# A change to a kernel

A Trainium2 kernel in raw Bass. Each change is traced through the code before it is run; then its result is given, and at the end why.

## The inputs

From the reference program:

~~~python
D_MODEL = 2048
BATCH = 1
SEQ = 256
DEPTH = 1
CHUNK = 64
EPS = 1e-6
M_HEADS = 4
M_DV = 256
M_DQK = 128
M_WIDTH = M_HEADS * M_DV
M_QK_WIDTH = M_HEADS * M_DQK
C_WIDTH = 1024
C_GROUPS = 8
C_KERNEL = 3
D_FF = 5504
F_KERNEL = 3
SPLIT_SIZES = (M_QK_WIDTH, M_QK_WIDTH, M_WIDTH, M_WIDTH, M_HEADS, M_HEADS,
               C_WIDTH, C_WIDTH, C_WIDTH, D_MODEL, D_MODEL)
IN_WIDTH = sum(SPLIT_SIZES)
F_GATE_OFFSET = 2 * M_QK_WIDTH + 2 * M_WIDTH + M_HEADS
DEPTH_2 = 2
N_MIXERS = 2
NORM_EPS = 1e-6
GLA_HEADS = 4
GLA_QK = D_MODEL // 2
GLA_V = D_MODEL
GLA_DK = GLA_QK // GLA_HEADS
GLA_DV = GLA_V // GLA_HEADS
GLA_GATE_RANK = 16
GLA_GATE_TAU = 16.0
GLA_CHUNK = 64
GLA_IN = 2 * GLA_QK + 2 * GLA_V + GLA_GATE_RANK
MLA_HEADS = 16
MLA_Q_RANK = 512
MLA_KV_RANK = 512
MLA_NOPE = 128
MLA_ROPE = 64
MLA_V = 128
MLA_WIDTH = MLA_HEADS * MLA_V
MLA_IN = MLA_Q_RANK + MLA_KV_RANK + MLA_ROPE + MLA_WIDTH
ROPE_THETA = 10000.0
Q_BLOCK = 128
_drawn_inputs = setup_inputs
def setup_inputs(seed=0):
    out = dict(first_inputs(seed))
    for name, value in second_inputs(seed + 1).items():
        if name != "x":
            out[name + "_2"] = value
    return out
def setup_inputs(seed=0):
    import zlib
    import numpy as np
    out = dict(_drawn_inputs(seed))
    spreads = {}
    factors = {'mlstm_head_g': 4.639, 'norm_ffn_g': 2.7, 'ffn_conv_b': 2.699}
    for name, (base, spread) in spreads.items():
        noise = np.random.default_rng([zlib.crc32(name.encode()), seed]).standard_normal(out[name].shape)
        drawn = base * np.exp(spread * noise) if base else spread * noise
        out[name] = __import__('jax').numpy.asarray(drawn.astype(out[name].dtype))
    for name, factor in factors.items():
        out[name] = (out[name] * factor).astype(out[name].dtype)
    return out
~~~

## The kernel

This version passes the check below. Parts that the changes do not touch are left out, as marked.

~~~python
from contextlib import ExitStack
import concourse.bass as bass
from concourse import mybir
P = 128
T = 256
D = 2048
KT = D // P
CHUNK = 64
PI = 3.14159265358979
PI_INSIDE = 3.1415925
EPS = 1e-6
M_HEADS, M_DV, M_DQK = 4, 256, 128
C_TILES = 1024 // P
# ... lines 14 to 16 left out
A_HEADS, A_RANK, A_NOPE, A_ROPE, A_V = 16, 512, 128, 64, 128
A_TILES = A_RANK // P
# ... lines 19 to 21 left out
FREE = 1
# ... lines 23 to 46 left out
def program(nc, x_in, stream_in, params_in, v_bias_in, gk2_in, positions_in, out):
# ... lines 48 to 67 left out
    with ctx:
# ... lines 69 to 81 left out
        n_hi = sb("n_hi", [P, KT, T], fp32r)
        n_lo = sb("n_lo", [P, KT, T], fp32r)
        par = sb("par", [P, N_PARAMS])
        normed_at = -(-nc.sbuf_base // 32) * 32
        normed = sb("normed", [P, 4, T])
# ... lines 87 to 116 left out
        yc_hi = a.place("yc_hi", [P, C_TILES, T], fp32r)
        yc_lo = a.place("yc_lo", [P, C_TILES, T], fp32r)
        hm_hi = a.place("hm_hi", [P, C_TILES, T], fp32r)
# ... lines 120 to 138 left out
        sig_o = a.place("sig_o", [P, 2, T])
# ... lines 140 to 145 left out
        h_std = a.place("h_std", [P, T])
        h_rstd = a.place("h_rstd", [P, T])
        h_norm = a.place("h_norm", [P, 2, T])
        hm = a.place("hm", [P, 2, T])
# ... lines 150 to 152 left out
        cz = a.place("cz", [P, T])
# ... lines 154 to 227 left out
        c_hi = a.place("c_hi", [P, 2 * A_TILES, T], fp32r)
        c_lo = a.place("c_lo", [P, 2 * A_TILES, T], fp32r)
# ... lines 230 to 245 left out
        latent = a.place("latent", [P, 2 * A_TILES, T])
# ... lines 247 to 275 left out
        par_head = pcols("g_head").rearrange("p (h c) -> p h c", h=M_HEADS)
# ... lines 277 to 298 left out
        sigo_ready = sem("sigo_ready")
# ... lines 300 to 351 left out
        hstd_ready = sem("hstd_ready")
        hm_ready = used_sem("hm_ready")
        hmhi_ready = sem("hmhi_ready")
        hmlo_ready = used_sem("hmlo_ready")
        h_normed = sem("h_normed")
        ychi_ready = sem("ychi_ready")
        yclo_ready = used_sem("yclo_ready")
# ... lines 359 to 409 left out
        chi_ready = sem("chi_ready")
        c_ready = sem("c_ready")
# ... lines 412 to 434 left out
        class Chain:
# ... lines 436 to 452 left out
            def link(self, ins):
                self.step(ins)
                self.wait()
        NORM = {n: k for k, n in enumerate(["mix", "ffn", "pre0", "out", "post0", "pre1", "post1"])}
        STAT = {n: k for k, n in enumerate(["mix", "ffn", "out", "post0", "pre1", "post1"])}
        STAT["pre0"] = STAT["out"]
        POOLED = {n: k for k, n in enumerate(["ffn", "out", "post0", "post1"])}
        UNSCALED = {n: k for k, n in enumerate(["mix", "ffn", "pre0", "pre1"])}
# ... lines 461 to 467 stand in the diff
                sp.dma_start(x[:, 4 * g:4 * g + 4, :], x_in[:, 4 * g:4 * g + 4, :]).then_inc(x_loaded[g], 16)
            load_x(0)
# ... lines 470 to 478 left out
            sp.dma_start(v_bias[:, :, :].rearrange("p h v -> p (h v)"),
                         v_bias_in.to_broadcast([P, M_HEADS * M_DV])).then_inc(bias_loaded, 16)
# ... lines 481 to 489 left out
            latent_at = base["latent"][0][0] // 2
            with sp.Fori(2, latent_at // 2) as i:
# ... lines 492 to 499 left out
            with sp.Fori(latent_at // 2 + 2, mla_at // 2) as i:
                for c in range(2):
                    load(2 * i + c, c, 2 * i + c)
            with sp.Fori(0, A_HEADS // 4) as i:
# ... lines 504 to 514 left out
        def _(pe):
# ... lines 516 to 529 left out
            def feature_tile(name, i, j, b, use, hi, lo, wait_act=None, ready=(), unscaled=None, between=None,
                             within=None):
                o = bank(b, name, i, use)[:, 0:T]
                for n in range(2):
                    s = unit(name, i, j + n)
                    for c in range(8):
                        if wait_act is not None and c % 4 == 0:
                            four = wait_act * KT // 4 + 2 * n + c // 4 + 1
                            pe.wait_ge(act_ready, 3 * four)
                            pe.wait_ge(act_ready_dve, four)
                        if unscaled is not None:
                            pe.wait_ge(xlo_ready, UNSCALED[unscaled] * KT + 8 * n + c + 1)
                        if c % 4 == 0:
                            for signal, per in ready:
                                pe.wait_ge(signal, FREE + (8 * n + c + 4) // per)
                        if 8 * n + c == 12 and within is not None:
                            within()
                        last = tile(o, s, c, hi, lo, 8 * n + c, n + c == 0, 8 * n + c == KT - 1)
                    last.then_inc(unit_done, 1)
                    if n == 0 and between is not None:
                        between()
# ... lines 551 to 606 left out
            def decays(i):
                pe.wait_ge(rows_ready, 1)
                pe.wait_ge(h_ready, FREE + i)
                for t in range(2):
                    nc.tensor.matmul(att[2][:, t:t + 1], a_row[:, t * P:(t + 1) * P],
                                     ident[0:M_HEADS, bass.ds(i, 1)], start=True, stop=True)
                nc.tensor.matmul(att[1][:, :], ones[0:M_HEADS, :], mm_own[:, i, :], start=True, stop=True)\
# ... lines 614 to 636 left out
            feature_tile("mix", 0, 2, 0, 0, n_hi, n_lo)
            token_tiles("mix", 0, 4, 4, 4, M_DV, n_hi, n_lo, between=mix_sum)
# ... lines 639 to 642 left out
            last.then_inc(mcol_made, 1)
            feature_tile("mix", 0, 8, 1, 1, n_hi, n_lo)
            feature_tile("mix", 0, 10, 0, 1, n_hi, n_lo)
# ... lines 646 to 657 stand in the diff
                feature_tile("mix", i, 2, 0, 0, n_hi, n_lo)
                decays(i)
                token_tiles("mix", i, 4, 4, 4, M_DV, n_hi, n_lo)
                decay_scores(i)
                feature_tile("mix", i, 8, 1, 1, n_hi, n_lo)
                weighted_values(i)
                feature_tile("mix", i, 10, 0, 1, n_hi, n_lo)
                feature_tile("mix", i, 12, 1, 2, n_hi, n_lo)
                feature_tile("mix", i, 14, 0, 2, n_hi, n_lo)
                head_sum(i)
                feature_tile("mix", i, 16, 1, 3, n_hi, n_lo)
                feature_tile("mix", i, 18, 0, 3, n_hi, n_lo)
                feature_tile("mix", i, 20, 1, 4, n_hi, n_lo)
                feature_tile("mix", i, 22, 0, 4, n_hi, n_lo)
            with pe.Fori(0, KT // 2) as i:
                for m in range(2):
                    feature_tile("merge", i, 6 * m, 1, 2 * m, n_hi, n_lo)
                    feature_tile("merge", i, 6 * m + 2, 0, 2 * m, n_hi, n_lo)
                    for n, (hi, lo) in enumerate(((hm_hi, hm_lo), (yc_hi, yc_lo))):
                        if n == 0:
                            pe.wait_ge(hmlo_ready, FREE + M_HEADS)
                        else:
                            pe.wait_ge(yclo_ready, FREE + 2 * M_HEADS)
# ... lines 681 to 685 left out
            with pe.Fori(0, KT // 2) as i:
                for m in range(2):
                    feature_tile("wout", i, 2 * m, 1 - m, 0, mg_hi, mg_lo, ready=((mglo_ready, 1),))
            feature_tile("wup", 0, 0, 1, 0, n_hi, n_lo, unscaled="ffn", within=norm_sum_ffn)
            feature_tile("wup", 0, 2, 0, 0, n_hi, n_lo)
            def up(i):
                for m in range(2):
                    feature_tile("wup", i, 2 * m, 1 - m, 0, n_hi, n_lo)
# ... lines 694 to 729 left out
            def gla(i):
                first = isinstance(i, int)
# ... lines 732 to 783 left out
            def latent_sum(n):
                pe.wait_ge(lsq_added, A_TILES * (n + 1))
                if n:
                    pe.wait_ge(lstd_ready, 1)
                nc.tensor.matmul(att[3][:, 0:T], ones[:, :], l_sumsq[:, n, :], start=True, stop=True)\
                    .then_inc(lstat_ready, 1)
            latent_bank = (acc[0], acc[1], tok[0], tok[1], att[0], att[1], att[2], acc[1])
            def early_block(t, half, c):
                k = 8 * half + c
                s = unit("latent", None, 4 * half + t)
# ... lines 794 to 798 left out
            bank(0, "latent", None, 0)
            bank(1, "latent", None, 0)
            pe.wait_ge(tok_taken, FREE + 2 * count(3, "latent", None, 0))
# ... lines 802 to 808 left out
            def late_tile(t, between):
                for half in range(2):
                    s = unit("latent", None, 2 * t + half)
                    for c in range(8):
                        if (half, c) == (1, 4):
                            between()
# ... lines 815 to 819 left out
                split_sum(psum_hi, psum_lo).then_inc(stat_ready, 1)
            late_tile(4, lambda: None)
            late_tile(5, norm_sum_pre1)
# ... lines 823 to 830 stand in the diff
                pe.wait_ge(c_ready, k0 + A_TILES)
                o = bank(b, "mla", i, use)
                s = unit("mla", i, j)
                for c in range(8):
                    m, k = divmod(c, A_TILES)
                    last = tile(o[:, m * T:(m + 1) * T], s, c, c_hi, c_lo, k0 + k, k == 0,
                                k == A_TILES - 1)
# ... lines 838 to 862 left out
            with pe.Fori(0, A_HEADS // 4) as i:
# ... lines 864 to 866 left out
                for n in range(2):
                    pair_tile(i, 2 * n + 2, 1, n, 0).then_inc(unit_done, 1)
                    pair_tile(i, 2 * n + 3, 0, n + 1, A_TILES).then_inc(unit_done, 1)
# ... lines 870 to 897 left out
        def _(act):
            chain = Chain(act, act_step)
            def split(name, i, j):
                u, s, use = unit_of(name, i, j + RING)
                high(u, s, use)
            def high(u, s, use):
# ... lines 904 to 907 left out
                nc.scalar.activation(w_hi[:, s, :], raw[:, s, :], ACT.Copy).then_inc(hi_ready, 1)
# ... lines 909 to 923 left out
            nc.scalar.activation(ones_r[:, :], ones[:, :], ACT.Copy)
# ... lines 925 to 933 left out
            for k in range(KT):
                if k == 2:
                    act.wait_ge(first_loaded, 16)
                    nc.scalar.activation(w_hi[:, 0, :], raw[:, 0, :], ACT.Copy).then_inc(hi_ready, 1)
                if k == 6:
                    act.wait_ge(raw_ready[0], 16)
                    nc.scalar.activation(w_hi[:, 1, :], raw[:, 1, :], ACT.Copy).then_inc(hi_ready, 1)
# ... lines 941 to 948 left out
            def gate_rows():
# ... lines 950 to 952 left out
                chain.link(nc.scalar.activation(f_row[32:64, :], f_row[32:64, :], ACT.Identity,
                                                bias=pcols("b_gate")[32:64, :]))
                chain.link(nc.scalar.activation(f_abs[32:64, :], f_row[32:64, :], ACT.Abs))
# ... lines 956 to 961 stand in the diff
                for j in range(24):
                    if j == (12 if first else 5):
                        act.wait_ge(h_ready, FREE + i)
                        act.wait_ge(bcast_ready, i + 1)
                        nc.scalar.activation(a_col[:, :], att[2][:, 0:2], ACT.Copy).then_inc(a_col_ready, 1)
# ... lines 967 to 979 left out
                        nc.scalar.activation(h_sq[:, :, :], h[:, :, :], ACT.Square).then_inc(hsq_ready, 1)
                    if j == 16 + late:
# ... lines 982 to 991 stand in the diff
                        nc.scalar.activation(yc_hi[:, 2 * i + n, :], cz[:, :], ACT.Copy)\
                            .then_inc(ychi_ready, 1)
                    split("mix", i, j)
                    if first and j == 0:
                        act.wait_ge(msum_added, 5)
                        nc.scalar.activation(msum_hi[:, :], squares_all[:, 0, :], ACT.Copy)\
                            .then_inc(msumhi_ready, 1)
                    if first and j == 3:
                        norm_std("mix")
                    if first and j == 6:
                        gate_rows()
                    if first and j == 7:
                        gate_logs_of_rows()
                    if j == (7 if first else 1):
# ... lines 1006 to 1008 left out
                    if j == (7 if first else 3):
# ... lines 1010 to 1012 left out
                    if j in (9, 11):
                        n = (j - 9) // 2
                        taken(act, 1 - n, "mix", i, 1)
                        nc.scalar.activation(sig_o[:, n, :], sig_o[:, n, :], ACT.Sigmoid,
                                             bias=par_mix[:, i, 2 + n:3 + n]).then_inc(sigo_ready, 1)
# ... lines 1018 to 1021 left out
                                             bias=par_mix[:, i, 4 + 3 * n:5 + 3 * n]).then_inc(cc_ready, 1)
            mix(0)
# ... lines 1024 to 1029 stand in the diff
                for j in range(12):
                    m, jj = divmod(j, 6)
                    if jj == 5:
                        act.wait_ge(merged_ready, FREE + 2 * i + m + 1)
                        nc.scalar.activation(mg_hi[:, 2 * i + m, :], merged[:, :], ACT.Copy)\
# ... lines 1035 to 1046 left out
            def residual_squares(name, n, per, scale, gain=None):
                def body(i, last):
                    for j in range(per):
                        if j in (per // 2 - 1, per - 1):
# ... lines 1051 to 1056 left out
                            if last and j == per - 1 and n == "ffn":
                                act.wait_ge(sq_added, FREE + KT * (POOLED[n] + 1))
                                nc.scalar.activation(fsum_hi[:, :], sumsq[:, :], ACT.Copy)\
# ... lines 1060 to 1062 left out
                with act.Fori(0, KT // 2 - 1) as i:
# ... lines 1064 to 1071 left out
            def up_high(i):
                act.wait_ge(fact_ready, FREE + i + 1)
                nc.scalar.activation(f_hi[:, i, :], f_act[:, :], ACT.Copy).then_inc(fhi_ready, 1)
# ... lines 1075 to 1118 left out
            def gla(i):
                for j in range(24):
# ... lines 1121 to 1142 left out
                    if j == 20:
                        act.wait_ge(osum_ready, i + 1)
                        act.wait_ge(osumlo_ready, FREE + i)
                        nc.scalar.activation(osum_hi[:, :], o_sum[:, :], ACT.Copy).then_inc(osumhi_ready, 1)
# ... lines 1147 to 1164 left out
            with act.Fori(1, G_HEADS) as i:
                gla(i)
            def mixer_output(name, n, gain, to, flip):
# ... lines 1168 to 1183 left out
                with act.Fori(0, KT // 2 - 1) as i:
# ... lines 1185 to 1195 left out
            def new_squares(q):
                for k in piece(q):
                    nc.scalar.activation(squares_all[:, k, :], x[:, k, :], ACT.Square)\
# ... lines 1199 to 1206 stand in the diff
            def latent_std(n):
                act.wait_ge(lstat_ready, n + 1)
                nc.scalar.activation(l_std[:, n, :], att[3][:, 0:T], ACT.Sqrt, bias=eps,
                                     scale=1.0 / A_RANK).then_inc(lstd_ready, 1)
            def latent_high(n):
                for k in range(A_TILES * n, A_TILES * (n + 1)):
                    act.wait_ge(cnormed_ready, k + 1)
                    nc.scalar.activation(c_hi[:, k, :], normed[:, k % 4, :], ACT.Copy)\
                        .then_inc(chi_ready, 1)
            def latent_square(k):
                act.wait_ge(latent_ready, k + 1)
                if k >= 2:
                    act.wait_ge(lsq_added, k - 1)
                nc.scalar.activation(l_square[:, k % 2, :], latent[:, k, :], ACT.Square)\
                    .then_inc(lsquare_ready, 1)
            for j in (4, 5, 6, 7):
                split("latent", None, j)
            act.wait_ge(total_ready, 1)
            nc.scalar.activation(psum_hi[:, :], squares_all[:, 0, :], ACT.Copy).then_inc(psumhi_ready, 1)
# ... lines 1226 to 1249 stand in the diff
                        n = j // 2 - 1
                        unit_is_done("mla", i, j)
                        nc.scalar.activation(qn[:, 2 * n:2 * n + 2, :], acc[1][:, :], ACT.Copy)\
                            .then_inc(acc_taken[1], 1)
                    if j == 0:
                        unit_is_done("mla", i, j)
                        act.wait_ge(qrope_ready, FREE + 8 * i)
                        nc.scalar.activation(q_r[:, :, :], acc[0][:, :], ACT.Copy)\
                            .then_inc(acc_taken[0], 1)
                    if j == 7:
                        unit_is_done("mla", i, j)
                        for t in range(2):
                            nc.scalar.activation(va[:, t, :], tok[t][:, :], ACT.Copy).then_inc(tok_taken, 1)
# ... lines 1263 to 1270 left out
                    if j in (10, 14):
                        for n in range((j - 10) // 2, (j - 10) // 2 + 2):
                            act.wait_ge(ptp_ready, 4 * i + n + 1)
                            nc.scalar.activation(probs_t[:, n % 2, :], att[n % 2][:, 0:3 * P], ACT.Copy)\
# ... lines 1275 to 1281 left out
                    if j in (13, 15):
                        for n in range(j - 13, j - 11):
                            act.wait_ge(aout_ready, FREE + 4 * i + n + 1)
                            nc.scalar.activation(mo_hi[:, 4 * i + n, :], a_out[:, n, :], ACT.Copy)\
# ... lines 1286 to 1289 left out
        def _(dve):
            chain = Chain(dve, dve_step)
            def split(name, i, j):
                u, s, _ = unit_of(name, i, j + RING)
                rest(u, s)
            def rest(u, s):
                dve.wait_ge(hi_ready, u + 1)
                nc.vector.tensor_tensor(w_lo[:, s, :], raw[:, s, :], w_hi[:, s, :].bitcast(fp32),
                                        ALU.subtract).then_inc(lo_ready, 1)
            def unit_is_done(name, i, j):
                dve.wait_ge(unit_done, unit_of(name, i, j)[0] + 1)
            def norm_rstd(n):
                dve.wait_ge(std_ready, NORM[n] + 1)
                nc.vector.reciprocal(rstd[:, :], std[:, :]).then_inc(rstd_ready, 1)
                dve.wait_ge(rstd_ready, NORM[n] + 1)
            dve.wait_ge(loaded, 16)
            def first_low(k):
                dve.wait_ge(xhi_ready, k + 1)
                nc.vector.scalar_tensor_tensor(
                    out=n_lo[:, k, :], in0=x[:, k, :], scalar=pcols("g_mix")[:, k:k + 1],
                    in1=n_hi[:, k, :].bitcast(fp32), op0=ALU.mult, op1=ALU.subtract).then_inc(xlo_ready, 1)
# ... lines 1311 to 1337 left out
            def gate_sums_of_logs():
# ... lines 1339 to 1350 left out
                chain.link(nc.vector.tensor_tensor(mm_row[:, 1, :], mm_row[:, 0, :], b_row[:, :], ALU.add))
                dve.wait_ge(const_ready, 4)
                for hd in range(M_HEADS):
                    last = nc.vector.tensor_scalar(mm_own[:, hd, :],
                                                   mm_row[:, :, :].rearrange("h a t -> h (a t)"),
                                                   ident[0:M_HEADS, hd:hd + 1], None, ALU.mult)
                last.then_inc(rows_ready, 1)
            def angles(part):
                if part == 0:
                    dve.wait_ge(pos_loaded, 16)
                    chain.link(nc.vector.tensor_scalar(ang[:, :], pos_i[:, :], pcols("inv_freq"), None, ALU.mult))
                    chain.link(nc.vector.tensor_scalar(turns_i[:, :], ang[:, :], 0.15915494309189535, None,
                                                       ALU.mult))
                    chain.link(nc.vector.tensor_copy(turns[:, :], turns_i[:, :]))
                elif part == 1:
                    source = ang[:, :]
                    for piece_of_turn in (6.28125, 0.0019340515136718750, 1.2556659146e-06):
                        chain.link(nc.vector.scalar_tensor_tensor(
# ... lines 1369 to 1371 left out
                    chain.link(nc.vector.tensor_scalar(red[:, 1, :], red[:, 0, :], 1.5707963267948966, None,
                                                       ALU.add))
                elif part < 4:
                    compare, edge, turn = ((ALU.is_gt, PI, -2 * PI), (ALU.is_lt, -PI, 2 * PI))[part - 2]
                    chain.link(nc.vector.tensor_scalar(wrap[:, :, :], red[:, :, :], edge, turn, compare,
                                                       ALU.mult))
                    chain.link(nc.vector.tensor_tensor(red[:, :, :], red[:, :, :], wrap[:, :, :], ALU.add))
# ... lines 1379 to 1383 left out
                    out=vm[:, t, :], in0=tok[t][:, 0:M_DV], scalar=rcol[:, t:t + 1], in1=v_bias[:, i, :],
                    op0=ALU.mult, op1=ALU.add).then_inc(tok_taken, 1)
# ... lines 1386 to 1391 stand in the diff
                for j in range(24):
                    if first and j == 1:
# ... lines 1394 to 1397 left out
                        nc.vector.tensor_tensor(msum_lo[:, :], squares_all[:, 0, :],
                                                msum_hi[:, :].bitcast(fp32), ALU.subtract)\
                            .then_inc(msumlo_ready, 1)
                    if first and j == 4:
                        norm_rstd("mix")
                        gate_rows()
                    if j == (4 if first else 1):
                        scaled_out("mix", i, 1, 1, qT[:, :])
                    if j == (5 if first else 3):
                        scaled_out("mix", i, 3, 0, kT[:, :])
                    if j == 7:
                        unit_is_done("mix", i, j)
                        if first:
# ... lines 1411 to 1415 left out
                        if first:
                            values(i, 1)
                    if j == (12 if first else 8):
                        dve.wait_ge(scores_ready, i + 1)
                        dve.wait_ge(mdecay_ready, i + 1)
                        chain.link(nc.vector.scalar_tensor_tensor(
# ... lines 1422 to 1424 left out
                        if not first:
# ... lines 1426 to 1432 left out
                    if j in (9, 11):
                        n = (j - 9) // 2
                        dve.wait_ge(hm_ready, FREE + 2 * i)
                        scaled_out("mix", i, j, 1 - n, sig_o[:, n, :])
                    if j == 10 + late:
                        dve.wait_ge(den_ready, i + 1)
                        chain.link(nc.vector.tensor_tensor(den[:, :], den_abs[:, :], floor[:, :],
                                                           ALU.max))
                        chain.link(nc.vector.reciprocal(rden[:, :], den[:, :]))
                        for v in range(2):
                            ins = nc.vector.tensor_tensor(h[:, v, :], att[1][:, v * T:(v + 1) * T],
                                                          rden[:, :], ALU.mult)
                            if v == 0:
                                chain.link(ins)
# ... lines 1447 to 1451 left out
                    if j in (15, 21):
# ... lines 1453 to 1456 left out
                        chain.link(nc.vector.scalar_tensor_tensor(
                            out=cu[:, :], in0=cu[:, :], scalar=par_mix[:, i, 5 + 3 * n:6 + 3 * n],
                            in1=cc[:, :], op0=ALU.add, op1=ALU.mult))
                        chain.link(nc.vector.tensor_scalar(cy[:, :], cu[:, :],
                                                           par_conv[:, i, 3 * n + 2:3 * n + 3], None,
                                                           ALU.mult))
                        for back, w in ((1, 1), (2, 0)):
                            chain.link(nc.vector.scalar_tensor_tensor(
# ... lines 1465 to 1467 left out
                    if j == 17 or j == 23:
                        n = (j - 17) // 6
                        dve.wait_ge(yclo_ready, FREE + 2 * i + n)
                        scaled_out("mix", i, j, 1 - n, cz[:, :])
                        taken(dve, 1 - n, "mix", i, 3 + n)
# ... lines 1473 to 1495 stand in the diff
                chain.done(M_HEADS - 1)
            with dve.Fori(0, KT // 2) as i:
# ... lines 1498 to 1515 left out
            def unscaled_low(n, i, m, scale):
                at = UNSCALED[n] * KT
                dve.wait_ge(xhi_ready, 2 * i + (at + m + 1))
                nc.vector.scalar_tensor_tensor(
                    out=n_lo[:, 2 * i + m, :], in0=x[:, 2 * i + m, :], scalar=scale[:, i, m:m + 1],
                    in1=n_hi[:, 2 * i + m, :].bitcast(fp32), op0=ALU.mult, op1=ALU.subtract)\
# ... lines 1522 to 1609 left out
            def gla(i):
                first = isinstance(i, int)
# ... lines 1612 to 1619 left out
                for j in range(24):
# ... lines 1621 to 1645 left out
                    if j == (1 if first else 0):
                        dve.wait_ge(gcum_ready, 1 if first else G_HEADS)
                        dve.wait_ge(decays_ready, FREE + 3 * i)
                        b = gcum[:, i, :, :].rearrange("p a (c t) -> p (a c) t", t=CHUNK)
                        nc.vector.tensor_tensor(
                            to_end[:, :, :].rearrange("p a (c t) -> p (a c) t", t=CHUNK),
                            b[:, :, CHUNK - 1:CHUNK].to_broadcast([P, 2 * T // CHUNK, CHUNK]), b,
                            ALU.subtract).then_inc(to_end_ready, 1)
# ... lines 1654 to 1690 left out
                    if j == 20:
                        dve.wait_ge(osumhi_ready, i + 1)
                        nc.vector.tensor_tensor(osum_lo[:, :], o_sum[:, :], osum_hi[:, :].bitcast(fp32),
                                                ALU.subtract).then_inc(osumlo_ready, 1)
# ... lines 1695 to 1708 left out
                    if first and j == 3:
                        dve.wait_ge(std_ready, NORM["out"] + 1)
                        nc.vector.reciprocal(out_rstd[:, :], std[:, :]).then_inc(rstd_ready, 1)
# ... lines 1712 to 1742 left out
            with dve.Fori(0, KT // 2 - 1) as i:
# ... lines 1744 to 1752 left out
            def scaled(q):
                tiles = slice(piece(q)[0], piece(q)[-1] + 1)
                at = q % 2 if q < 2 else 2 * (q % 2)
                to = normed[:, at:at + len(piece(q)), :]
# ... lines 1757 to 1764 left out
            def new_low(q):
                for k in piece(q):
                    dve.wait_ge(xhi_ready, UNSCALED["pre1"] * KT + k + 1)
                    nc.vector.scalar_tensor_tensor(
                        out=n_lo[:, k, :], in0=x[:, k, :], scalar=pcols("g_pre1")[:, k:k + 1],
                        in1=n_hi[:, k, :].bitcast(fp32), op0=ALU.mult, op1=ALU.subtract)\
                        .then_inc(xlo_ready, 1)
            for q in range(PIECES):
                tiles, part = scaled(q)
                if q >= 2:
                    new_low(q - 1)
                new_x(q, tiles, part)
                if q == 1:
# ... lines 1778 to 1784 stand in the diff
                dve.wait_ge(lstd_ready, n + 1)
                chain.link(nc.vector.reciprocal(l_rstd[:, n, :], l_std[:, n, :]))
                for k in range(A_TILES * n, A_TILES * (n + 1)):
                    if k >= 4:
                        dve.wait_ge(c_ready, k - 3)
                    nc.vector.scalar_tensor_tensor(
# ... lines 1791 to 1796 stand in the diff
                                               squares_all[:, wide:2 * wide, :], ALU.add)
            def evicted(k):
                unit_is_done("latent", None, 4 + k if k < 4 else 2 * k + 1)
                b = (acc[0], acc[1], tok[0], tok[1], att[0], att[1], att[2], acc[1])[k]
                nc.vector.tensor_tensor(latent[:, k, :], b[:, 0:T], rstd[:, :], ALU.mult)\
                    .then_inc(latent_ready, 1)
            split("latent", None, 4)
            split("latent", None, 5)
            dve.wait_ge(squares_ready, KT // 4 + KT)
            total_step(0, 8).then_inc(total_step_done, 1)
            split("latent", None, 6)
            total_step(1, 4).then_inc(total_step_done, 1)
            total_step(2, 2).then_inc(total_step_done, 1)
            split("latent", None, 7)
            total_step(3, 1).then_inc(total_ready, 1)
            dve.wait_ge(psumhi_ready, 1)
            nc.vector.tensor_tensor(psum_lo[:, :], squares_all[:, 0, :], psum_hi[:, :].bitcast(fp32),
                                    ALU.subtract).then_inc(psumlo_ready, 1)
            for j in (8, 9, 10):
                split("latent", None, j)
            norm_rstd("pre1")
            for k in range(5):
                evicted(k)
            split("latent", None, 11)
            evicted(5)
# ... lines 1822 to 1840 stand in the diff
                nc.vector.tensor_tensor(to[at:at + HALF, :], rope_t[rows, 0, :], rope_t[rows, 1, :],
                                        ALU.subtract).then_inc(ready, 1)
                nc.vector.tensor_tensor(to[at + HALF:at + A_ROPE, :], rope_t[rows, 2, :],
                                        rope_t[rows, 3, :], ALU.add).then_inc(ready, 1)
            taken(dve, 0, "krope", None, 0)
            taken(dve, 1, "krope", None, 0)
# ... lines 1847 to 1855 left out
            with dve.Fori(0, A_HEADS // 4) as i:
                chain.loop(i, 2 + 4 * 2)
                for j in range(16):
# ... lines 1859 to 1875 left out
                    if j in (6, 12):
                        first = 2 * (j // 12)
# ... lines 1878 to 1916 left out
        def _(pool):
            chain = Chain(pool, pool_step)
            gp = nc.gpsimd
            def add_squares(n, with_gain=False):
# ... lines 1921 to 1925 left out
                chain.link(gp.memset(sumsq[:, :], 0.0))
                def add(i, m):
                    pool.wait_ge(sq_ready, 2 * i + (k * KT + m + 1))
                    pool.wait_ge(sq_added, FREE + 2 * i + (k * KT + m))
                    ins = gp.tensor_tensor(sumsq[:, :], sumsq[:, :], square[:, m, :], ALU.add)
                    if with_gain:
                        ins = gp.tensor_tensor(sumsq_g[:, :], sumsq_g[:, :], square_g[:, m, :], ALU.add)
                    ins.then_inc(sq_added, 1)
                direct = n in ("post0", "post1")
                with pool.Fori(0, KT // 2 - direct) as i:
# ... lines 1936 to 1941 left out
            def add_scaled():
                def four(g):
                    pool.wait_ge(scaled_ready, 2 * g + 1)
                    tiles = bass.ds(4 * g, 2)
                    gp.tensor_tensor(x[:, tiles, :], x[:, tiles, :], normed[:, 0:2, :], ALU.add)\
                        .then_inc(x_added_pool, 1)
                with pool.Fori(0, KT // 8) as pair:
# ... lines 1949 to 1958 left out
            chain.wait()
            gp.affine_select(out=ident[:, :], in_=ident[:, :], compare_op=ALU.not_equal, fill=1.0, base=0,
                             pattern=[[-1, P]], channel_multiplier=1).then_inc(const_ready, 1)
            gp.affine_select(out=future[:, :], in_=future[:, :], compare_op=ALU.is_gt, fill=0.0, base=0,
                             pattern=[[-1, P]], channel_multiplier=1).then_inc(const_ready, 1)
            with pool.Fori(0, M_HEADS) as i:
                pool.wait_ge(hsq_ready, i + 1)
                gp.tensor_tensor(h_sum[:, :], h_sq[:, 0, :], h_sq[:, 1, :], ALU.add).then_inc(hsum_ready, 1)
                pool.wait_ge(hmhi_ready, i + 1)
                gp.tensor_tensor(hm_lo[:, bass.ds(2 * i, 2), :], hm[:, :, :],
                                 hm_hi[:, bass.ds(2 * i, 2), :].bitcast(fp32), ALU.subtract)\
                    .then_inc(hmlo_ready, 1)
                for n in range(2):
                    pool.wait_ge(ychi_ready, 2 * i + n + 1)
                    gp.tensor_tensor(yc_lo[:, 2 * i + n, :], cz[:, :],
                                     yc_hi[:, 2 * i + n, :].bitcast(fp32), ALU.subtract)\
                        .then_inc(yclo_ready, 1)
            with pool.Fori(0, KT // 2) as i:
                for m in range(2):
                    taken(pool, 1, "merge", i, 2 * m + 1)
                    taken(pool, 0, "merge", i, 2 * m + 1)
                    pool.wait_ge(mglo_ready, FREE + 2 * i + m)
# ... lines 1981 to 1983 left out
                    gp.tensor_tensor(mg_lo[:, 2 * i + m, :], merged[:, :],
                                     mg_hi[:, 2 * i + m, :].bitcast(fp32), ALU.subtract)\
                        .then_inc(mglo_ready, 1)
            add_squares("ffn")
            with pool.Fori(0, F_TILES) as i:
                pool.wait_ge(fhi_ready, i + 1)
                gp.tensor_tensor(f_lo[:, i, :], f_act[:, :], f_hi[:, i, :].bitcast(fp32), ALU.subtract)\
# ... lines 1991 to 2001 left out
            with pool.Fori(0, G_HEADS) as i:
# ... lines 2003 to 2009 left out
                chain.link(gp.tensor_tensor(o_sum2[:, :, :], o_sq[:, 0:2, :], o_sq[:, 2:4, :], ALU.add))
# ... lines 2011 to 2013 left out
                gp.tensor_tensor(og_lo[:, bass.ds(4 * i, 2), :], o_norm[:, 0:2, :],
                                 og_hi[:, bass.ds(4 * i, 2), :].bitcast(fp32), ALU.subtract)\
                    .then_inc(oglo_ready, 1)
# ... lines 2017 to 2027 stand in the diff
            chain.wait()
            for b in (0, 2):
# ... lines 2030 to 2033 left out
            for k in range(2 * A_TILES):
                pool.wait_ge(lsquare_ready, k + 1)
                if k:
                    pool.wait_ge(lsq_added, k)
# ... lines 2038 to 2045 stand in the diff
                taken(pool, 0, "mla", i, 0)
                pool.wait_ge(qrope_ready, FREE + 8 * i)
# ... lines 2048 to 2060 left out
                for n in range(4):
                    pool.wait_ge(mohi_ready, 4 * i + n + 1)
                    gp.tensor_tensor(mo_lo[:, 4 * i + n, :], a_out[:, n, :],
                                     mo_hi[:, 4 * i + n, :].bitcast(fp32), ALU.subtract)\
# ... lines 2065 to 2068 left out
def kernel(**inputs):
# ... lines 2070 to 2074 left out
    ins = {n: nc.dram_tensor(n, v.shape, mybir.dt.from_np(v.dtype), kind="ExternalInput").ap()
# ... lines 2076 to 2195 left out
~~~

## The check

Each version is built for the chip and then run in the instruction-level simulator with its race detector on. The run must end, and the outputs must be finite and agree with the reference within bounds. A version can fail by a data race, a semaphore race, a deadlock, NaN or inf, wrong values, a read of memory that it has not written, or a refusal by the build. The simulator fills memory that was never written with NaN and refuses most reads of bytes that still belong to an earlier tile.

## Change 1, to the kernel above

~~~diff
--- before.py
+++ after.py
@@ -461,7 +461,7 @@
         def piece(q):
             return (q,) if q < 2 else (2 * q - 2, 2 * q - 1)
         PIECES = KT // 2 + 1
-        LATE = 4
+        LATE = 6
         @block.sync
         def _(sp):
             def load_x(g):
@@ -646,12 +646,12 @@
             decays(0)
             decay_scores(0)
             feature_tile("mix", 0, 12, 1, 2, n_hi, n_lo)
+            feature_tile("mix", 0, 14, 0, 2, n_hi, n_lo)
             weighted_values(0)
-            feature_tile("mix", 0, 14, 0, 2, n_hi, n_lo)
             feature_tile("mix", 0, 16, 1, 3, n_hi, n_lo)
             feature_tile("mix", 0, 18, 0, 3, n_hi, n_lo)
+            feature_tile("mix", 0, 20, 1, 4, n_hi, n_lo)
             head_sum(0)
-            feature_tile("mix", 0, 20, 1, 4, n_hi, n_lo)
             feature_tile("mix", 0, 22, 0, 4, n_hi, n_lo)
             with pe.Fori(1, M_HEADS) as i:
                 feature_tile("mix", i, 0, 1, 0, n_hi, n_lo)
@@ -823,8 +823,7 @@
             late_tile(6, lambda: None)
             pe.wait_ge(latent_ready, 2)
             late_tile(7, lambda: latent_sum(0))
-            feature_tile("krope", None, 0, 0, 0, n_hi, n_lo)
-            latent_sum(1)
+            feature_tile("krope", None, 0, 0, 0, n_hi, n_lo, between=lambda: latent_sum(1))
             pe.wait_ge(latent_ready, 2 * A_TILES)
             feature_tile("krope", None, 2, 1, 0, n_hi, n_lo)
             def pair_tile(i, j, b, use, k0):
@@ -956,6 +955,10 @@
             def gate_logs_of_rows():
                 chain.link(nc.scalar.activation(f_exp[32:64, :], f_abs[32:64, :], ACT.Exp, scale=-1.0))
                 nc.scalar.activation(f_log[32:64, :], f_exp[32:64, :], ACT.Ln, bias=1.0).then_inc(row_log, 1)
+            def head_high(i):
+                act.wait_ge(hm_ready, FREE + 2 * i + 2)
+                nc.scalar.activation(hm_hi[:, bass.ds(2 * i, 2), :], hm[:, :, :], ACT.Copy)\
+                    .then_inc(hmhi_ready, 1)
             def mix(i):
                 first = isinstance(i, int)
                 late = LATE if first else 0
@@ -982,10 +985,8 @@
                         act.wait_ge(hstat_ready, i + 1)
                         nc.scalar.activation(h_std[:, :], att[3][:, 0:T], ACT.Sqrt, bias=eps,
                                              scale=1.0 / M_DV).then_inc(hstd_ready, 1)
-                    if j == (23 if first else 18):
-                        act.wait_ge(hm_ready, FREE + 2 * i + 2)
-                        nc.scalar.activation(hm_hi[:, bass.ds(2 * i, 2), :], hm[:, :, :], ACT.Copy)\
-                            .then_inc(hmhi_ready, 1)
+                    if j == 18 and not first:
+                        head_high(i)
                     if j in (19, 23):
                         n = (j - 19) // 4
                         act.wait_ge(cz_ready, 2 * i + n + 1)
@@ -1024,6 +1025,7 @@
             act.wait_ge(rope_red, 1)
             nc.scalar.activation(sine[:, :], red[:, 0, :], ACT.Sin).then_inc(rope_ready, 1)
             nc.scalar.activation(cosine[:, :], red[:, 1, :], ACT.Sin).then_inc(rope_ready, 1)
+            head_high(0)
             with act.Fori(1, M_HEADS) as i:
                 mix(i)
             with act.Fori(0, KT // 2) as i:
@@ -1199,8 +1201,11 @@
                         .then_inc(squares_ready, 1)
             for q in range(PIECES):
                 new_high(q)
-                if q >= 5:
-                    split("latent", None, q - 5)
+                if q == 5:
+                    split("latent", None, 0)
+                    split("latent", None, 1)
+                if q in (6, 7):
+                    split("latent", None, q - 4)
                 if q:
                     new_squares(q - 1)
             new_squares(PIECES - 1)
@@ -1226,24 +1231,22 @@
             for j in (8, 9, 10):
                 split("latent", None, j)
             norm_std("pre1")
-            for k in range(5):
+            split("latent", None, 11)
+            for k in range(6):
                 latent_square(k)
-            split("latent", None, 11)
-            latent_square(5)
             split("latent", None, 12)
             split("latent", None, 13)
             latent_square(6)
+            latent_std(0)
             split("latent", None, 14)
-            latent_std(0)
+            latent_high(0)
+            latent_square(7)
             split("latent", None, 15)
-            latent_square(7)
-            for j in range(4):
+            latent_std(1)
+            split("krope", None, 0)
+            latent_high(1)
+            for j in (1, 2, 3):
                 split("krope", None, j)
-                if j == 0:
-                    latent_high(0)
-                if j == 1:
-                    latent_std(1)
-                    latent_high(1)
             with act.Fori(0, A_HEADS // 4) as i:
                 for j in range(16):
                     if j in (2, 4):
@@ -1386,6 +1389,19 @@
             def scaled_out(name, i, j, b, to):
                 unit_is_done(name, i, j)
                 nc.vector.tensor_tensor(to, acc[b][:, 0:T], rstd[:, :], ALU.mult).then_inc(acc_taken[b], 1)
+            def head_normed(i):
+                dve.wait_ge(hstd_ready, i + 1)
+                chain.link(nc.vector.reciprocal(h_rstd[:, :], h_std[:, :]))
+                dve.wait_ge(hmlo_ready, FREE + i)
+                dve.wait_ge(sigo_ready, 2 * i + 2)
+                for v in range(2):
+                    nc.vector.scalar_tensor_tensor(
+                        out=h_norm[:, v, :], in0=h[:, v, :], scalar=par_head[:, i, v:v + 1],
+                        in1=h_rstd[:, :], op0=ALU.mult, op1=ALU.mult).then_inc(h_normed, 1)
+                for v in range(2):
+                    dve.wait_ge(h_normed, 2 * i + v + 1)
+                    nc.vector.tensor_tensor(hm[:, v, :], h_norm[:, v, :], sig_o[:, v, :],
+                                            ALU.mult).then_inc(hm_ready, 1)
             def mix(i):
                 first = isinstance(i, int)
                 late = LATE if first else 0
@@ -1473,23 +1489,13 @@
                         nc.vector.scalar_tensor_tensor(
                             out=cz[:, :], in0=cz[:, :], scalar=par_mix[:, i, 6 + 3 * n:7 + 3 * n],
                             in1=cy[:, :], op0=ALU.add, op1=ALU.mult).then_inc(cz_ready, 1)
-                    if j == (22 if first else 17):
-                        dve.wait_ge(hstd_ready, i + 1)
-                        chain.link(nc.vector.reciprocal(h_rstd[:, :], h_std[:, :]))
-                        dve.wait_ge(hmlo_ready, FREE + i)
-                        dve.wait_ge(sigo_ready, 2 * i + 2)
-                        for v in range(2):
-                            nc.vector.scalar_tensor_tensor(
-                                out=h_norm[:, v, :], in0=h[:, v, :], scalar=par_head[:, i, v:v + 1],
-                                in1=h_rstd[:, :], op0=ALU.mult, op1=ALU.mult).then_inc(h_normed, 1)
-                        for v in range(2):
-                            dve.wait_ge(h_normed, 2 * i + v + 1)
-                            nc.vector.tensor_tensor(hm[:, v, :], h_norm[:, v, :], sig_o[:, v, :],
-                                                    ALU.mult).then_inc(hm_ready, 1)
+                    if j == 17 and not first:
+                        head_normed(i)
                     if first and j in (9, 10, 11, 16, 18):
                         angles((9, 10, 11, 16, 18).index(j))
                     split("mix", i, j)
             mix(0)
+            head_normed(0)
             with dve.Fori(1, M_HEADS) as i:
                 chain.loop(i - 1, 13)
                 mix(i)
@@ -1778,7 +1784,10 @@
                     new_low(0)
                 if q == 2:
                     split("glaout", KT // 2 - 1, 3)
-                if q >= 5:
+                if q == 6:
+                    split("latent", None, 0)
+                    split("latent", None, 1)
+                if q >= 7:
                     split("latent", None, q - 5)
             new_low(PIECES - 1)
             def latent_normed(n):
@@ -1791,6 +1800,11 @@
                         out=normed[:, k % 4, :], in0=latent[:, k, :],
                         scalar=pcols("g_latent")[:, k:k + 1], in1=l_rstd[:, n, :],
                         op0=ALU.mult, op1=ALU.mult).then_inc(cnormed_ready, 1)
+            def latent_low(n):
+                for k in range(A_TILES * n, A_TILES * (n + 1)):
+                    dve.wait_ge(chi_ready, k + 1)
+                    nc.vector.tensor_tensor(c_lo[:, k, :], normed[:, k % 4, :], c_hi[:, k, :].bitcast(fp32),
+                                     ALU.subtract).then_inc(c_ready, 1)
             def total_step(n, wide):
                 dve.wait_ge(total_step_done, n)
                 return nc.vector.tensor_tensor(squares_all[:, 0:wide, :], squares_all[:, 0:wide, :],
@@ -1822,19 +1836,21 @@
             split("latent", None, 12)
             evicted(6)
             split("latent", None, 13)
+            latent_normed(0)
             split("latent", None, 14)
             evicted(7)
-            latent_normed(0)
+            latent_low(0)
             split("latent", None, 15)
-            for j in range(4):
+            latent_normed(1)
+            split("krope", None, 0)
+            latent_low(1)
+            for j in (1, 2, 3):
                 if j in (1, 3):
                     n = j // 2
                     unit_is_done("krope", None, j)
                     nc.vector.tensor_tensor(kr[:, n, :], acc[n][:, 0:T], rstd[:, :], ALU.mult)\
                         .then_inc(acc_taken[n], 1)
                 split("krope", None, j)
-                if j == 1:
-                    latent_normed(1)
             def rotated(n, to, ready):
                 rows = slice(HALF * n, HALF * (n + 1))
                 at = A_ROPE * (n % 2)
@@ -2017,11 +2033,6 @@
                 chain.done(G_HEADS)
             add_squares("post0")
             pool.wait_ge(x_new, PIECES)
-            def latent_low(n):
-                for k in range(A_TILES * n, A_TILES * (n + 1)):
-                    pool.wait_ge(chi_ready, k + 1)
-                    gp.tensor_tensor(c_lo[:, k, :], normed[:, k % 4, :], c_hi[:, k, :].bitcast(fp32),
-                                     ALU.subtract).then_inc(c_ready, 1)
             chain.link(gp.memset(l_sumsq[:, :, :], 0.0))
             chain.step(gp.memset(causal[:, :], 0.0))
             gp.memset(kr_m[:, :, :], 0.0).then_inc(krm_zero, 1)
@@ -2038,8 +2049,6 @@
                 n = k // A_TILES
                 gp.tensor_tensor(l_sumsq[:, n, :], l_sumsq[:, n, :], l_square[:, k % 2, :], ALU.add)\
                     .then_inc(lsq_added, 1)
-            latent_low(0)
-            latent_low(1)
             pool.wait_ge(krm_ready, 4)
             with pool.Fori(0, A_HEADS // 4) as i:
                 chain.loop(i, 4)
~~~

### Trace

1. The hunks in order.
- `LATE` goes 4 to 6. This moves the first head's `10 + late` blocks on ACT and DVE and its `16 + late` block on ACT.
- PE: `weighted_values(0)` goes behind unit tile 14, and `head_sum(0)` behind tile 20.
- PE: `latent_sum(1)` (bank att[3]) moves between the two units of krope tile 0.
- ACT: `head_high` is split out (hm_ready wait, hm_hi write, hmhi_ready increment). For head 0 it leaves j == 23 and runs after `mix(0)` and the two Sin activations.
- ACT: the splits of latent units 0 to 3 are regrouped, and the latent tail is reordered.
- DVE: `head_normed` is split out (h_rstd, h_norm, hm, hm_ready). For head 0 it leaves j == 22 and runs after `mix(0)`.
- DVE: the latent splits are regrouped, and `latent_low` arrives from Pool (c_lo, c_ready). Its Pool copy and two calls go.

2. `LATE`. DVE's `den_ready` wait moves from j = 14 to j = 16. PE issues `weighted_values(0)` after units 14 and 15 instead of after 12 and 13. By j = 16, DVE has already passed `split("mix", 0, 15)`, which prepares unit 15 + RING, so units 14 and 15 do not depend on anything behind the wait. ACT's `hstat_ready` wait moves from j = 20 to j = 22, and `head_sum(0)` follows units 20 and 21 instead of 18 and 19. Both sides shift by one tile, so the relation is kept. Lines 967 to 979, which hold the Square's condition, are only partly printed. What is printed shows no cycle here.

3. `head_normed(0)` after DVE's `mix(0)`. Which waits in the rest of DVE's `mix(0)` need something that hm used to set off? The old order in `mix(0)` was: j = 22 writes hm and raises hm_ready twice; j = 23 goes on to the convolution. At j = 23 the printed lines are:
`n = (j - 17) // 6` gives n = 1, then `dve.wait_ge(yclo_ready, FREE + 2 * i + n)`.
With FREE = 1 and i = 0 the threshold is 2. At j = 17 it was 1.

4. What does yclo_ready start at? It is `used_sem("yclo_ready")`. PE waits at merge for `FREE + 2 * M_HEADS` = 9, while Pool gives 2 increments for each of 4 heads = 8. So it starts at 1. The same holds for hmlo_ready: PE waits for 5 against 4 increments, and DVE's `FREE + i` = 1 for head 0 must be met before any increment. Threshold 2 therefore needs one real Pool increment, that of yc_lo tile 0. The wait protects cz, which Pool still reads for tile 0.

5. What must Pool have done before that increment? Its loop at i = 0 reads:
`pool.wait_ge(hsq_ready, 1)`, then h_sum;
`pool.wait_ge(hmhi_ready, 1)`, then hm_lo from hm and hm_hi;
then for n = 0 `pool.wait_ge(ychi_ready, 1)`, then yc_lo with `.then_inc(yclo_ready, 1)`.
These stand in one instruction stream, so the hmhi_ready wait comes before the yc_lo subtract. No hunk touches this loop. Pool cannot raise yclo_ready to 2 before hmhi_ready reaches 1.

6. Who raises hmhi_ready first? Only `head_high`. For head 0 it is called after `mix(0)` on ACT and begins with `act.wait_ge(hm_ready, FREE + 2 * 0 + 2)` = 3. hm_ready is a used_sem starting at 1, so both of head 0's increments are needed. They come from `head_normed(0)`. In DVE's stream that call stands after `mix(0)` returns, thus behind the j = 23 wait of step 3. The j == 17 call is guarded by `not first`.

7. The closed chain for head 0:
- DVE at j = 23 waits for yclo_ready >= 2;
- Pool's yc_lo tile 0 stands behind its wait for hmhi_ready >= 1;
- ACT's `head_high(0)` waits for hm_ready >= 3;
- DVE's `head_normed(0)` stands behind DVE's own j = 23 wait.
Could another increment free it? Printed yclo_ready increments occur only in Pool's loop, and printed hmhi_ready increments only in `head_high`. Could ACT block earlier as well? At j = 23, ACT waits for `cz_ready` >= 2, which DVE gives at j = 23 after the same yclo wait, so ACT does not even reach `head_high(0)`. The chain closes on every schedule.

8. Was it open before? DVE raised hm_ready at j = 22. ACT's old block stood at j == 23, ahead of the `j in (19, 23)` block and its cz_ready wait. Pool then passed hm_lo and yc_lo tile 0, and DVE's j = 23 was released. The old placement was the last one that worked.

9. Later heads keep j = 17 on DVE and j = 18 on ACT, both ahead of 23, so the cycle belongs to head 0 alone.

10. `latent_low` on DVE. It reads normed and c_hi, both SBUF, and waits `chi_ready >= k + 1`. ACT's `latent_high(0)` waits for cnormed_ready, raised by `latent_normed(0)` earlier on DVE. For n = 1, `latent_normed(1)` waits for c_ready >= k - 3, from 1 to 4, and `latent_low(0)` now precedes it on the same engine. In-order issue satisfies these, and the semaphores cover completion. c_lo is written before PE's `c_ready` wait.

11. `latent_sum(1)` between krope units 0 and 1 needs `lsq_added` = 8 and `lstd_ready` = 1. ACT gives latent_square(7) and latent_std(0) before `split("krope", None, 0)`. ACT's latent_std(1) precedes that split, and the split prepares a unit RING later. Nothing printed closes a cycle, though RING is not shown. All of this lies far beyond head 0.

12. Weighing. The cycle of step 7 is certain and is reached at the end of the first mixer head, before every latent change. No unordered access in the printed lines precedes it. The forecast is a hang: DVE at j = 23, ACT on cz_ready, Pool on hmhi_ready, and PE starved soon after.

Verdict before the run: it deadlocks (chance of passing: 2 in 100).

### Result

The version deadlocked.

~~~text
DeadlockException: Deadlock detected!
simulate(): machine quiescent with 11 timeline(s) still parked — deadlock:
  Core 0: PL waits for ACT, ACT waits for DVE, DVE waits for PL.
  The program has branches, so an instruction said to be still to come may never run.
  Core 0: PL is stuck at I-10358 (FusedRegOps, just before kernel.py:1984): hmhi_ready (Sem170) is 0 and must be >= 1. ACT I-5821 (Activation, kernel.py:960) would add 1, but comes 5 instructions after I-5814, where ACT is stuck; 1 more instruction would add to it.
  Core 0: ACT is stuck at I-5814 (Activation, kernel.py:993): cz_ready (Sem115) is 1 and must be >= 2. DVE I-7834 (TensorScalarPtr, kernel.py:1489) would add 1, but comes 2 instructions after I-7831, where DVE is stuck; 2 more instructions would add to it.
  Core 0: DVE is stuck at I-7831 (EventSemaphore, just before kernel.py:1391): yclo_ready (Sem174) is 1 and must be >= 2. PL I-9717 (TensorTensor, kernel.py:1989) would add 1, but c
~~~

## Trying a fix

Step 7 names this cycle: Pool stuck on `hmhi_ready` 0 of 1, ACT on `cz_ready` 1 of 2, DVE on `yclo_ready` 1 of 2; the message is cut inside DVE's line. Pool must subtract `yc_lo` before awaiting `hmhi_ready`; reordering there keeps both moved blocks.

~~~diff
--- before.py
+++ after.py
@@ -1981,8 +1981,4 @@
                 pool.wait_ge(hsq_ready, i + 1)
                 gp.tensor_tensor(h_sum[:, :], h_sq[:, 0, :], h_sq[:, 1, :], ALU.add).then_inc(hsum_ready, 1)
-                pool.wait_ge(hmhi_ready, i + 1)
-                gp.tensor_tensor(hm_lo[:, bass.ds(2 * i, 2), :], hm[:, :, :],
-                                 hm_hi[:, bass.ds(2 * i, 2), :].bitcast(fp32), ALU.subtract)\
-                    .then_inc(hmlo_ready, 1)
                 for n in range(2):
                     pool.wait_ge(ychi_ready, 2 * i + n + 1)
@@ -1990,4 +1986,8 @@
                                      yc_hi[:, 2 * i + n, :].bitcast(fp32), ALU.subtract)\
                         .then_inc(yclo_ready, 1)
+                pool.wait_ge(hmhi_ready, i + 1)
+                gp.tensor_tensor(hm_lo[:, bass.ds(2 * i, 2), :], hm[:, :, :],
+                                 hm_hi[:, bass.ds(2 * i, 2), :].bitcast(fp32), ALU.subtract)\
+                    .then_inc(hmlo_ready, 1)
             with pool.Fori(0, KT // 2) as i:
                 for m in range(2):
~~~

Tile 0 of `yc_lo` now needs only ACT's copy at j = 19, so DVE passes j = 23 and reaches `head_normed(0)`. Later heads raise `hmlo_ready` after j = 23, before the next head's j = 17 needs it. Counts stay the same. The earlier `yc_lo` write could meet an overlapping tile's last use, and the latent tail is still unrun, but its printed waits close no cycle. A pass is likely. Chance of passing: 83 in 100.

The patched version passed the check.

The pass confirms that the new Pool order ends the deadlock and that the latent changes run with it; the patched version was not run on a chip. The patch cures the fault and keeps the change, but it swaps an order in all heads: `hm_lo`, which stood ahead of both `yc_lo` subtracts, now follows both. "Pool must subtract `yc_lo`" is too wide: before `hmhi_ready`, tile 0 suffices. "Needs only ACT's copy" omits `pool.wait_ge(hsq_ready, i + 1)`.

## Why change 1 failed

The message shows the deciding rule: an engine's stream does not pass an unmet wait, so an increment behind one is out of reach even when its own data is ready. Before the change, the lines of `head_normed` stood at DVE's `j == 22` and those of `head_high` ahead of ACT's `cz_ready` wait at `j == 23`, so neither stood behind a wait of the cycle.

A chip would hang as well (not run): the Trainium skill's page on debugging hangs lists an unsatisfiable set of semaphore waits as a usual cause.

The trace in hindsight. The forecast of a hang was right, and steps 5 to 7 decided it. Step 4 inferred from thresholds that a `used_sem` starts at 1, its definition being left out; the message settles that for `yclo_ready`, which stood at 1 before any increment in Pool's loop. Step 8 goes too far with "the last one that worked": DVE's block could also have stood at `j == 23`, ahead of the `yclo_ready` wait. Steps 2 and 11 rested on left-out lines: the Square's condition and `RING`. The patched version keeps the latent changes of steps 10 and 11 and passed, so in the simulator they do no harm.

To carry over. When a block that raises a semaphore is moved later on one engine, read in order the stream of every engine that waits on it, directly or through another engine: an unrelated increment standing behind such a wait may be what the moved block's own engine needs before it gets there.
